# A change to a kernel

A Trainium2 kernel in Tile for eight cores. Each change is traced through the code before it is run; then its result is given, and at the end why.

## The inputs

From the reference program:

~~~python
D_MODEL = 1024
BATCH = 1
SEQ = 256
DEPTH = 2
HEAD_DIM = 64
N_MIXERS = 2
MOBA_HEADS = 16
MOBA_BLOCK = 256
MOBA_TOPK = 3
MOBA_Q_CHUNK = 32
DIL_GROUPS = ((128, 1), (512, 4), (2048, 16))
DIL_HEADS_PER_GROUP = 4
DIL_HEADS = DIL_HEADS_PER_GROUP * len(DIL_GROUPS)
DIL_BLOCK = 128
D_FF = 4 * D_MODEL
ROPE_THETA = 10000.0
LN_EPS = 1e-5
DEEPNORM_ALPHA = (2.0 * DEPTH) ** 0.25
DEEPNORM_BETA = (8.0 * DEPTH) ** -0.25
N_LAYERS_A = (DEPTH + N_MIXERS - 1) // N_MIXERS
N_LAYERS_B = DEPTH // N_MIXERS
kernel_name = "hybrid_moba_dilated_sqrelu_deepnorm"
_drawn_inputs = setup_float32
def setup_float32(seed: int = 0) -> dict:
    key = jax.random.key(0)
    ks = jax.random.split(key, 12)
    f32 = jnp.float32
    moba_w = MOBA_HEADS * HEAD_DIM
    dil_w = DIL_HEADS * HEAD_DIM
    x = jax.random.normal(ks[0], (BATCH, SEQ, D_MODEL), f32)
    moba_w_qkv = jax.random.normal(ks[1], (N_LAYERS_A, D_MODEL, 3 * moba_w), f32) * D_MODEL ** -0.5
    moba_w_o = jax.random.normal(ks[2], (N_LAYERS_A, moba_w, D_MODEL), f32) * (moba_w ** -0.5 * DEEPNORM_BETA)
    dil_w_qkv = jax.random.normal(ks[3], (N_LAYERS_B, D_MODEL, 3 * dil_w), f32) * D_MODEL ** -0.5
    dil_w_o = jax.random.normal(ks[4], (N_LAYERS_B, dil_w, D_MODEL), f32) * (dil_w ** -0.5 * DEEPNORM_BETA)
    mlp_w_in = jax.random.normal(ks[5], (DEPTH, D_MODEL, D_FF), f32) * D_MODEL ** -0.5
    mlp_w_out = jax.random.normal(ks[6], (DEPTH, D_FF, D_MODEL), f32) * (D_FF ** -0.5 * DEEPNORM_BETA)
    ln_mix_g = 1.0 + 0.02 * jax.random.normal(ks[7], (DEPTH, D_MODEL), f32)
    ln_mix_b = 0.02 * jax.random.normal(ks[8], (DEPTH, D_MODEL), f32)
    ln_mlp_g = 1.0 + 0.02 * jax.random.normal(ks[9], (DEPTH, D_MODEL), f32)
    ln_mlp_b = 0.02 * jax.random.normal(ks[10], (DEPTH, D_MODEL), f32)
    return {"x": x, "moba_w_qkv": moba_w_qkv, "moba_w_o": moba_w_o,
            "dil_w_qkv": dil_w_qkv, "dil_w_o": dil_w_o,
            "mlp_w_in": mlp_w_in, "mlp_w_out": mlp_w_out,
            "ln_mix_g": ln_mix_g, "ln_mix_b": ln_mix_b,
            "ln_mlp_g": ln_mlp_g, "ln_mlp_b": ln_mlp_b}
def setup_float32(seed=0):
    import zlib
    import numpy as np
    out = dict(_drawn_inputs(seed))
    spreads = {}
    factors = {}
    for name, (base, spread) in spreads.items():
        noise = np.random.default_rng([zlib.crc32(name.encode()), seed]).standard_normal(out[name].shape)
        drawn = base * np.exp(spread * noise) if base else spread * noise
        out[name] = __import__('jax').numpy.asarray(drawn.astype(out[name].dtype))
    for name, factor in factors.items():
        out[name] = (out[name] * factor).astype(out[name].dtype)
    return out
def setup_inputs():
    return {k: jnp.asarray(v).astype(jnp.bfloat16) for k, v in setup_float32(0).items()}
~~~

## The kernel

This version passes the check below. Parts that the changes do not touch are left out, as marked.

~~~python
import numpy as np
import ml_dtypes
import concourse.bass as bass
from concourse import mybir
BF = mybir.dt.bfloat16
F32 = mybir.dt.float32
ACT = mybir.ActivationFunctionType
ALU = mybir.AluOpType
AX = mybir.AxisListType
ALPHA = float((2.0 * 2) ** 0.25)
EPS = 1e-5
NEG = -1.0e30
D = 1024
def input_shard_spec():
    m = ("core_a", "core_b", "hbm")
    return {
        "mlp_w_in": (None, None, m),
        "mlp_w_out": (None, m, None),
    }
def _tables():
    inv = 1.0 / (10000.0 ** (np.arange(0, 64, 2, dtype=np.float32) / 64))
    ang = np.arange(256, dtype=np.float32)[:, None] * inv[None, :]
    cos, sin = np.cos(ang).T, np.sin(ang).T
    ident = np.eye(128)
# ... lines 25 to 38 left out
    blk = np.where(p[:, None] % 32 == p[None, :] % 32, 1.0 / D, 0.0).astype(np.float32)
    sel = np.where(np.arange(4)[:, None] == p[None, :] // 32, 1.0, 0.0).astype(ml_dtypes.bfloat16)
    return tabs, cs, mb, blk, sel
def kernel(tc, ins, outs):
# ... lines 43 to 45 left out
    PE, DV, SC, SP = nc.tensor, nc.vector, nc.scalar, nc.sync
# ... lines 47 to 50 left out
    blk_d = nc.inline_tensor(blk_np, name="blk")
    sel_d = nc.inline_tensor(sel_np, name="sel")
    ET = mybir.EngineType
# ... lines 54 to 57 left out
    ):
        uid = [0]
        def T(shape, dt=BF, name=None):
            uid[0] += 1
            return sb.tile(shape, dt, name=f"{name or 't'}{uid[0]}")
        def PS(bank, shape, dt=F32, name="p"):
            uid[0] += 1
            return pp.tile(shape, dt, name=f"{name}{uid[0]}", offset=2048 * bank)
        def gate(later, earlier):
            tc.add_manual_dep(
                later.ins, earlier.ins.name,
                mybir.DependencyInfo(mybir.DependencyClass.Sync, mybir.DependencyReason.DATA),
                reason="pace the load behind an exchange",
            )
        zero = T([128, 512], BF, "zero")
        DV.memset(zero[:], 0.0)
        scratch = PS(7, [128, 512])
        def warm(n, cols=512):
            for _ in range(n):
                PE.matmul(scratch[:, 0:cols], lhsT=zero[:, 0:128], rhs=zero[:, 0:cols], start=True, stop=True)
        tabs = T([128, 256], BF, "tabs")
        xs = T([128, 2, D], BF, "x")
        SP.dma_start(out=xs[:, 0, :], in_=x[0, 0:128, :])
        SC.dma_start(out=tabs[:], in_=tabs_d[:, :])
        SC.dma_start(out=xs[:, 1, :], in_=x[0, 128:256, :])
        cs = T([32, 512], BF, "cs")
        SC.dma_start(out=cs[:], in_=cs_d[:, :])
        pid = SP.partition_id()
        SC.preload_act_table_set("natural_log_exp_and_others")
        ident, tri = tabs[:, 0:128], tabs[:, 128:256]
        perm_t = T([128, 128], BF, "perm")
        perm = perm_t[:]
        rope = T([128, 512], BF, "rope")
        cosT, sinT = rope[:, 0:256], rope[:, 256:512]
        wqkv = ins["moba_w_qkv"][0].rearrange("(k p) f -> p k f", p=128)
        wA = []
        for t in (1, 0, 2):
            w = T([128, 8, 128], BF, "wA")
            for ks in ([slice(0, 4), slice(4, 8)] if t == 0 else [slice(0, 8)]):
                SP.dma_start(out=w[:, ks, :], in_=wqkv[:, ks, bass.ds(pid * 128 + 1024 * t, 128)])
            wA.append(w)
        wk, wq, wv = wA
        hx = T([128, 256], BF, "hx")
        SP.dma_start(
            out=hx[:],
            in_=x[0].rearrange("(t s) (c j) -> s c t j", s=8, c=4)[bass.ds(pid, 1)].rearrange("s c t j -> (s c) t j"),
        )
        sel = T([128, 128], BF, "sel")
        pc = T([128, 4, 2, 256], BF, "pc")
        nc.gpsimd.memset(sel[:], 0.0)
        nc.gpsimd.memset(pc[:], 0.0)
        nc.gpsimd.dma_start(out=sel[0:4, :], in_=sel_d[:, :])
        for i, nm in enumerate(("ln_mix_g", "ln_mix_b", "ln_mlp_g", "ln_mlp_b")):
            nc.gpsimd.dma_start(out=pc[0:4, i, :, :], in_=ins[nm].rearrange("l (c j) -> c l j", c=4))
        blk = T([128, 128], F32, "blk")
        woA = T([128, 8, D], BF, "woA")
        wo_v = ins["moba_w_o"][0].rearrange("(k p) f -> p k f", p=128)
        for i in range(4):
            SP.dma_start(out=woA[:, 2 * i:2 * i + 2, :], in_=wo_v[:, 2 * i:2 * i + 2, :])
        win = [T([128, 8, 512], BF, "win") for _ in range(2)]
        wout = [T([128, 4, D], BF, "wout") for _ in range(2)]
        def load_win(l, after, fs=(0, 1), parts=(0, 1)):
            v = ins["mlp_w_in"][l].rearrange("(k p) f -> p k f", p=128)
            for f in fs:
                for i in parts:
                    sl = slice(f + 4 * i, f + 4 * i + 3, 2)
                    d = SP.dma_start(out=win[l][:, sl, :], in_=v[:, sl, :])
                    gate(d, after)
        def load_wout(l, after, lo=0, hi=4):
            v = ins["mlp_w_out"][l].rearrange("(k p) f -> p k f", p=128)
            for i in range(lo, hi):
                d = SP.dma_start(out=wout[l][:, i, :], in_=v[:, i, :])
                gate(d, after)
        hi64 = (pid // 2) * 64
        half = pid % 2
        dqkv = ins["dil_w_qkv"][0].rearrange("(k p) f -> p k f", p=128)
        wB = T([128, 8, 9, 64], BF, "wB")
        WORD = [(1, 0), (1, 1), (0, 0), (0, 1), (1, 2), (0, 2), (2, 0), (2, 1), (2, 2)]
        def load_wB(lo, hi, after):
            for pos in range(lo, hi):
                t, g = WORD[pos]
                d = SP.dma_start(out=wB[:, :, pos, :], in_=dqkv[:, :, bass.ds(hi64 + 768 * t + 256 * g, 64)])
                gate(d, after)
        mb = T([128, 768], BF, "mb")
        woB1 = T([128, 4, D], BF, "woB1")
        woB2 = T([128, 2, D], BF, "woB2")
        dwo = ins["dil_w_o"][0].rearrange("(g h d) f -> g d h f", g=3, h=4)
        def load_B(after):
            load_win(1, after, (0,))
            SP.dma_start(out=woB1[0:64, :, :], in_=dwo[0])
            SP.dma_start(out=woB1[64:128, :, :], in_=dwo[1])
            for b_ in range(2):
                SP.dma_start(out=woB2[64 * b_:64 * b_ + 64, :, :], in_=dwo[2][:, b_::2, :])
        oA_s, oA_r = T([128, 8, 32], BF, "oAs"), T([128, 8, 32], BF, "oAr")
        oB_s, oB_r = T([128, 8, 2, 16], BF, "oBs"), T([128, 2, 8, 16], BF, "oBr")
        hT_s = [[T([128, 4, 32], BF, "hTs") for _ in range(2)] for _ in range(3)]
        hT_r = [[T([128, 2, 8, 32], BF, "hTr") for _ in range(4)] for _ in range(3)]
        pt_s = [[T([128, 8, 64], BF, "pts") for _ in range(4)] for _ in range(2)]
        pt_r = [[T([128, 8, 64], BF, "ptr") for _ in range(4)] for _ in range(2)]
        y_s, y_r = T([128, 256], BF, "ys"), T([32, 8, D], BF, "yr")
        rT_s = [T([128, 32], BF, "rTs") for _ in range(3)]
        rT_r = [T([128, 8, 32], BF, "rTr") for _ in range(3)]
        shared = [oA_r, oB_r, y_r] + sum(hT_r, []) + sum(pt_r, []) + rT_r
        NS = 25
        G = [list(range(8))]
        with tc.collective(replica_groups=G, shared_outs=[t[:] for t in shared], sems=NS) as cc:
            sem_i = [0]
            def xch2(pairs, pat):
                sem = cc.sems[sem_i[0]]
                sem_i[0] += 1
                kw = dict(rearrange=pat) if pat.split("->")[0].count("S") else dict(repeat=pat)
                inc = sum(cc.remote_dma_broadcast_einops(d, s_, remote_sem=sem, **kw) for d, s_ in pairs)
                cc.wait_inc(sem, inc, acquire=[d for d, _ in pairs])
            def xch(dst, src, pat):
                dst, src = (t[:] if not isinstance(t, bass.AP) else t for t in (dst, src))
                s = cc.sems[sem_i[0]]
                sem_i[0] += 1
                kw = dict(rearrange=pat) if pat.split("->")[0].count("S") else dict(repeat=pat)
                inc = cc.remote_dma_broadcast_einops(dst, src, remote_sem=s, **kw)
                cc.wait_inc(s, inc, acquire=[dst])
            warm(5)
            gbc = T([128, 3, 8, 32], BF, "gbc")
            DV.memset(gbc[:], 0.0)
# ... lines 181 to 190 left out
            sc_ = T([32, 2, 4, 32], BF, "ropesel")
            id32 = ident[0:32, 0:32]
            for b_ in range(4):
                DV.tensor_copy(sc_[:, 0, b_, :], id32)
                DV.tensor_scalar_mul(sc_[:, 1, b_, :], id32, 1.0 if b_ % 2 else -1.0)
            xT = T([128, 8, 256], BF, "xT")
            for t in range(2):
                for i, cp in enumerate((SC.copy, DV.tensor_copy)):
                    p = PS(2 * t + i, [128, 4, 128], BF)
                    for k in range(4):
                        PE.transpose(p[:, k, :], xs[:, t, 512 * i + 128 * k:512 * i + 128 * k + 128], ident)
                    cp(xT[:, 4 * i:4 * i + 4, 128 * t:128 * t + 128], p[:])
            p = PS(6, [128, 512])
            for i in range(2):
                PE.matmul(p[:, 256 * i:256 * i + 256], lhsT=sc_[:, i].rearrange("p b k -> p (b k)"), rhs=cs[:, 256 * i:256 * i + 256], start=True, stop=True)
            SC.copy(rope[:], p[:])
            pv_ = lambda ap: ap.rearrange("p (a b f) -> p a b f", b=2, f=32)
            for b_ in range(2):
                DV.tensor_copy(pv_(perm)[:, :, b_, :], pv_(ident)[:, :, 1 - b_, :])
            def proj(p, w):
                for k in range(8):
                    PE.matmul(p[:], lhsT=w[:, k, :], rhs=xT[:, k, :], start=(k == 0), stop=(k == 7))
            pK, pQ = PS(4, [128, 256]), PS(5, [128, 256])
            pKp, pQp = PS(6, [128, 256]), PS(0, [128, 256])
            rawk, rawq = T([128, 256], BF, "rawk"), T([128, 256], BF, "rawq")
            qr = T([128, 256], BF, "qr")
            proj(pK, wk)
            SC.copy(rawk[:], pK[:])
            warm(1)
            proj(pQ, wq)
            SC.activation(rawq[:], pQ[:], ACT.Copy, scale=0.125)
            PE.matmul(pKp[:], lhsT=perm, rhs=rawk[:], start=True, stop=True)
            tri3 = T([128, 384], BF, "tri3")
            DV.memset(tri3[:, 128:256], 0.0)
            DV.tensor_copy(tri3[:, 0:128], tri)
            DV.tensor_copy(tri3[:, 256:384], tri)
            SA = [[PS(2 + 2 * t + h, [128, 128 + 128 * t]) for h in range(2)] for t in range(2)]
            PE.matmul(pQp[:], lhsT=perm, rhs=rawq[:], start=True, stop=True)
            for t in range(2):
                for h in range(2):
                    PE.matmul(SA[t][h][:], lhsT=ident, rhs=tri3[:, 128 * t:128 + 256 * t], start=True, stop=False)
            def rot(dst, raw, pp_, cos, sin, t=None):
                rows, n = raw.shape[0], raw.shape[1]
                t1, t2 = T([rows, n], BF, "t1"), T([rows, n], BF, "t2")
                DV.tensor_mul(t1[:], raw, cos)
                DV.tensor_mul(t2[:], pp_, sin)
                if dst is not None:
                    DV.tensor_add(dst, t1[:], t2[:])
                return t1, t2
            kparts = rot(None, rawk[:], pKp[:], cosT, sinT)
            rot(qr[:], rawq[:], pQp[:], cosT, sinT)
            warm(2)
            for t in range(2):
                for h in range(2):
                    r0 = 64 * h
                    for i, kp in enumerate(kparts):
                        PE.matmul(SA[t][h][:], lhsT=qr[r0:r0 + 64, 128 * t:128 * t + 128], rhs=kp[r0:r0 + 64, 0:128 + 128 * t], start=False, stop=(i == 1), tile_position=(r0, 0))
            vA = T([128, 2, 128], BF, "vA")
            pV = PS(1, [128, 2, 128])
# ... lines 250 to 253 left out
            P_ = T([128, 2, 384], BF, "P")
            for t, (a, b) in enumerate(((0, 128), (128, 384))):
                for h in range(2):
                    DV.tensor_reduce(nm[:, h, t:t + 1], SA[t][h][:], axis=AX.X, op=ALU.max, negate=True)
                    SC.activation(P_[:, h, a:b], SA[t][h][:], ACT.Exp, bias=nm[:, h, t:t + 1])
            SC.copy(vA[:], pV[:])
            PTp = [PS(6, [128, 2, 128], BF), PS(0, [128, 2, 128], BF), PS(1, [128, 2, 128], BF)]
            PT = T([128, 6, 128], BF, "PT")
            Zp, Op = [PS(2, [128, 128]), PS(4, [128, 128])], [PS(3, [128, 128]), PS(5, [128, 128])]
            for h in range(2):
                PE.transpose(PTp[0][:, h, :], P_[:, h, 0:128], ident)
            DV.tensor_copy(PT[:, 0:2, :], PTp[0][:])
            warm(1)
            for h in range(2):
                for j in range(2):
                    PE.transpose(PTp[1 + h][:, j, :], P_[:, h, 128 + 128 * j:256 + 128 * j], ident)
                DV.tensor_copy(PT[:, 2 + 2 * h:4 + 2 * h, :], PTp[1 + h][:])
            par = T([128, 4, 2, 256], BF, "par")
            rZ = T([128, 256], F32, "rZ")
            oA_v = oA_s[:].rearrange("p s (h i) -> p h i s", h=2)
            for t in range(2):
                for dst, is_z in ((Zp[t], True), (Op[t], False)):
                    for h in range(2):
                        r0 = 64 * h
                        for j in range(t + 1):
                            blk_i = h if t == 0 else 2 + 2 * h + j
                            lt = ones[:, 0:64] if is_z else vA[:, j, r0:r0 + 64]
                            PE.matmul(dst[r0:r0 + 64, :], lhsT=lt, rhs=PT[:, blk_i, :], start=(j == 0), stop=(j == t), tile_position=(0, r0))
                cs_ = slice(128 * t, 128 * t + 128)
                SC.activation(rZ[:, cs_], Zp[t][:], ACT.Ln)
            for t in range(2):
                cs_ = slice(128 * t, 128 * t + 128)
                SC.activation(rZ[:, cs_], rZ[:, cs_], ACT.Exp, scale=-1.0)
                lastA = DV.tensor_mul(
                    oA_v[:, t], Op[t][:].rearrange("p (i s) -> p i s", s=8), rZ[:, cs_].rearrange("p (i s) -> p i s", s=8)
                )
            xch(oA_r, oA_s, "R p S f -> S p R f")
            for i in range(4):
                p = PS((6, 0, 1, 2)[i], [128, 512])
                PE.matmul(p[:], lhsT=sel[:], rhs=pc[:, i, :, :].rearrange("c l j -> c (l j)"), start=True, stop=True)
                SC.copy(par[:, i, :, :].rearrange("p l j -> p (l j)"), p[:])
            LN_ID = ((0, 0), (1, 0), (0, 1))
            gp = PS(4, [128, 3, 2, 2, 4])
            for n, (kind, li) in enumerate(LN_ID):
                for q in range(2):
                    for f in range(2):
                        PE.matmul(gp[:, n, q, f, :], lhsT=pc[:, 2 * kind + q, li, 128 * f:128 * f + 128], rhs=ident[:, 0:4], start=True, stop=True)
            warm(1)
            load_win(0, lastA)
            aI = T([128, 2, 128], BF, "aI")
            a_hi = float(np.float32(ALPHA).astype(ml_dtypes.bfloat16))
            DV.tensor_scalar_mul(aI[:, 0, :], ident, a_hi)
            DV.tensor_scalar_mul(aI[:, 1, :], ident, ALPHA - a_hi)
            col = T([128, 32], F32, "col")
            DV.tensor_reduce(col[:], ident.rearrange("p (c t) -> p t c", c=4), axis=AX.X, op=ALU.add)
            for c in range(4):
                DV.tensor_scalar_mul(blk[:, 32 * c:32 * c + 32], col[:], 1.0 / D)
            half_v = DV.partition_id() % 2
            half_s = SC.partition_id() % 2
            cosB, sinB = T([128, 256], BF, "cB"), T([128, 256], BF, "sB")
            cosq, sinq = T([128, 128], BF, "cq"), T([128, 128], BF, "sq")
            for d, s_ in ((cosB, cosT), (sinB, sinT)):
                DV.tensor_copy(d[:].rearrange("p (r t) -> p r t", r=8), s_.rearrange("p (t r) -> p r t", r=8))
            for d, s_ in ((cosq, cosT), (sinq, sinT)):
                DV.tensor_copy(d[:].rearrange("p (r i) -> p r i", r=8), s_[:, bass.ds(half_v * 128, 128)].rearrange("p (i r) -> p r i", r=8))
            for n in range(3):
                DV.tensor_copy(gbc[:, n, :, 0:2].rearrange("p (c f) q -> p c f q", f=2), gp[:, n].rearrange("p q f c -> p c f q"))
            ecol, emat = T([128, 1], BF, "ecol"), T([128, 128], BF, "emat")
            DV.tensor_add(ecol[:], ident[:, 2:3], ident[:, 3:4])
            DV.tensor_copy(emat[:], ecol[:].to_broadcast([128, 128]))
            def residual(zs, hprev, first=True):
                for f in range(2):
                    for i in range(2):
                        PE.matmul(zs[f][:], lhsT=aI[:, i, :], rhs=hprev[:, 128 * f:128 * f + 128], start=(first and i == 0), stop=(not first and i == 1))
            def stats_mm(p, st):
                for f in range(2):
                    PE.matmul(p, lhsT=blk[:], rhs=st[:, f, :], start=(f == 0), stop=(f == 1))
            gn, b_out = T([128, 256], BF, "gn"), par[:, 3, 1, :]
            DV.tensor_scalar_mul(gn[:], par[:, 2, 1, :], -1.0)
            class Out:
                def __init__(self, zs, mean_bank, sq_bank):
                    self.zs = zs
                    self.zg = T([128, 256], F32, "zg")
                    self.S, self.Q = T([128, 2], F32, "S"), T([128, 2], F32, "Q")
                    self.junk = T([128, 2, 128], BF, "junk")
                    self.mean, self.sq = PS(mean_bank, [128, 1])[:], PS(sq_bank, [128, 1])[:]
                def stats(self, f):
                    fs = slice(128 * f, 128 * f + 128)
                    DV.tensor_reduce(self.S[:, f:f + 1], self.zs[f][:], axis=AX.X, op=ALU.add)
                    SC.activation(self.junk[:, f, :], self.zs[f][:], ACT.Square, accum_out=self.Q[:, f:f + 1])
                    DV.tensor_mul(self.zg[:, fs], self.zs[f][:], gn[:, fs])
                def finish(self, eps_ap, dst):
                    sd, b, rs = (T([128, 1], F32, "lnsc") for _ in range(3))
                    for f in range(2):
                        for p, c in ((self.mean, self.S), (self.sq, self.Q)):
                            PE.matmul(p, lhsT=blk[:], rhs=c[:, f:f + 1], start=(f == 0), stop=(f == 1))
                    DV.scalar_tensor_tensor(b[:], self.mean, self.mean, eps_ap, ALU.mult, ALU.subtract, reverse1=True)
                    SC.activation(sd[:], self.sq, ACT.Sqrt, bias=b[:])
                    t1 = T([128, 256], F32, "lt1")
                    DV.scalar_tensor_tensor(t1[:], gn[:], self.mean, self.zg[:], ALU.mult, ALU.subtract)
                    DV.reciprocal(rs[:], sd[:])
                    DV.scalar_tensor_tensor(dst, t1[:], rs[:], b_out, ALU.mult, ALU.add)
            class Fold:
                def __init__(self, n, zs, st_bank, t_banks, eps_ap):
                    self.n, self.zs, self.st_bank = n, zs, st_bank
                    kind, li = LN_ID[n]
                    self.g, self.b = par[:, 2 * kind, li, :], par[:, 2 * kind + 1, li, :]
                    st = T([128, 2, 2], F32, "st")
                    junk = T([128, 2, 128], BF, "junk")
                    zg = T([128, 256], BF, "zg")
                    tp = [PS(b_, [128, 128], BF) for b_ in t_banks]
                    def S(f):
                        DV.tensor_reduce(st[:, f, 0:1], zs[f][:], axis=AX.X, op=ALU.add)
                    def Q(f):
                        SC.activation(junk[:, f, :], zs[f][:], ACT.Square, accum_out=st[:, f, 1:2])
                    def Z(f):
                        fs = slice(128 * f, 128 * f + 128)
                        DV.tensor_mul(zg[:, fs], zs[f][:], self.g[:, fs])
                        PE.transpose(tp[f][:], zg[:, fs], ident)
                    def send(f):
                        e = (SC.copy if f == 0 else DV.tensor_copy)(hT_s[n][f][:].rearrange("p c t -> p (c t)"), tp[f][:])
                        pairs = [(hT_r[n][2 * f + cp][:], hT_s[n][f][:, 2 * cp:2 * cp + 2, :]) for cp in range(2)]
                        for p_ in ([pairs] if f else [pairs[:1], pairs[1:]]):
                            xch2(p_, "R p c t -> S p c R t")
                        return e
                    self.st, self.eps_ap = st, eps_ap
                    def first():
                        Z(0)
                        S(0)
                        send(0)
                        Q(0)
                    def second():
                        Z(1)
                        S(1)
                        Q(1)
                        self.sent = send(1)
                    def both():
                        Z(0)
                        Z(1)
                        send(0)
                        Q(0)
                        S(1)
                        S(0)
                        Q(1)
                        self.sent = send(1)
                    self.first, self.second, self.both = first, second, both
                def scalars(self, want_rs):
# ... lines 401 to 416 left out
                    self.nv, self.nm, self.rs = nv, nm_, rs
                def rows(self, bank):
                    n = self.n
                    p = scratch[:, 0:32] if bank is None else PS(bank, [128, 32])[:]
                    PE.matmul(p, lhsT=sTx[n][0:32].rearrange("t c q -> t (c q)"), rhs=ident[0:32, 0:32], start=True, stop=True)
                    e = DV.tensor_copy(rT_s[n][:], p)
                    xch(rT_r[n], rT_s[n], "R p t -> S p R t")
                    return e
                def centred(self):
                    self.t1 = T([128, 256], F32, "ct")
                    for f in range(2):
                        fs = slice(128 * f, 128 * f + 128)
                        DV.scalar_tensor_tensor(self.t1[:, fs], self.zs[f][:], self.nm[:], self.g[:, fs], ALU.add, ALU.mult)
                def h(self, dt):
                    h = T([128, 256], dt, "h")
                    DV.scalar_tensor_tensor(h[:], self.t1[:], self.rs[:], self.b, ALU.mult, ALU.add)
                    return h
            def uv_mm(n, p, w, ks, r):
                for i, k in enumerate(ks):
                    PE.matmul(p[32 * i:32 * i + 32, :], lhsT=gbc[:, n, k, :], rhs=w[:, k, :], start=(r == 0), stop=(r == 1), tile_position=(0, 32 * i))
            def hT_chunk(n, k):
                c, f = k // 2, k % 2
                return hT_r[n][2 * f + c // 2][:, c % 2, :, :].rearrange("p r t -> p (r t)")
            KF = [[0, 2, 4, 6], [1, 3, 5, 7]]
            zA = [PS(3, [128, 128]), PS(5, [128, 128])]
            for R in range(8):
                for f in range(2):
                    for c in range(4):
                        PE.matmul(zA[f][32 * c:32 * c + 32, :], lhsT=oA_r[:, R, :], rhs=woA[:, R, 256 * c + 128 * f:256 * c + 128 * f + 128], start=(R == 0), stop=False, tile_position=(0, 32 * c))
            residual(zA, hx[:], False)
            warm(2)
            def mlp_uv(l, n, bank):
                uvp = PS(bank, [128, 512])
                uv_mm(n, uvp, win[l], KF[0], 0)
                return uvp, lambda: uv_mm(n, uvp, win[l], KF[1], 1)
            def mlp_fold(l, F, rows_bank, uvp, after_rows=None, after_p=None, nxt=None, late_uv=None, gap=None):
                n = F.n
                uvs = T([128, 512], BF, "uvs")
                F.scalars(False)
                if late_uv:
                    late_uv()
                SC.copy(uvs[:], uvp[:])
                if not nxt:
                    SC.preload_act_table_set("sqrt_and_others")
                a = T([128, 4, 256], BF, "a")
                up = [PS(b_, [128, 256]) for b_ in (0, 1, 2, 6)]
                def up_mm(j, k):
                    PE.matmul(up[j][:], lhsT=win[l][:, k, 128 * j:128 * j + 128], rhs=hT_chunk(n, k), start=(k == 0), stop=False)
                for k in (0, 2):
                    for j in range(4):
                        up_mm(j, k)
                ge = F.rows(rows_bank)
                F.centred()
                for j in range(4):
# ... lines 471 to 476 left out
                DV.tensor_scalar(ve[:], F.nv[:], -1.0, F.eps_ap, ALU.mult, ALU.add)
                DV.tensor_scalar_mul(va[:], ve[:], ALPHA)
                DV.tensor_scalar(epn[:], ve[:], ve[:], EPS, ALU.mult, ALU.mult)
                h32 = F.h(F32)
                hs = T([128, 2, 256], BF, "hs")
                DV.tensor_scalar_mul(hs[:, 0, :], h32[:], va[:])
                DV.scalar_tensor_tensor(hs[:, 1, :], h32[:], va[:], hs[:, 0, :], ALU.mult, ALU.subtract)
                rows = rT_r[n][:].rearrange("p r t -> p (r t)")
                for j in range(4):
                    for k in KF[1]:
                        up_mm(j, k)
                    PE.matmul(up[j][:], lhsT=uvs[:, 128 * j:128 * j + 128], rhs=rows, start=False, stop=True)
                    r = T([128, 256], F32, "r")
                    SC.activation(r[:], up[j][:], ACT.Relu)
                    DV.tensor_mul(a[:, j, :], r[:], r[:])
                po = [[PS(b_, [128, 256]) for b_ in bb] for bb in ((4, 5), (3, 0), (6, 4), (5, 3))]
                def mm_out(qs, js, cis=(0, 1)):
                    for j in js:
                        for q in qs:
                            f, cp = q // 2, q % 2
                            for ci in cis:
                                m = 2 * (2 * cp + ci) + f
                                PE.matmul(po[q][ci][:], lhsT=wout[l][:, j, 128 * m:128 * m + 128], rhs=a[:, j, :], start=(j == 0), stop=(j == 3))
                def piece(q):
                    dv = pt_s[l][q][:].rearrange("p s (c t) -> p c s t", c=2)
                    s8_ = lambda ap: ap.rearrange("p (s t) -> p s t", s=8)
                    r = DV.tensor_copy(dv[:, 0], s8_(po[q][0][:]))
                    SC.copy(dv[:, 1], s8_(po[q][1][:]))
                    xch(pt_r[l][q], pt_s[l][q], "R p S f -> S p R f")
                    if after_p:
                        after_p(q, r)
                mm_out([0, 1], range(3))
                for q in range(2):
                    mm_out([q], [3])
                    piece(q)
                zs = [PS(1, [128, 128]), PS(2, [128, 128])]
                for q in range(2, 4):
                    for ci in range(2):
                        mm_out([q], range(4), (ci,))
                    piece(q)
                for f in range(2):
                    for i in range(2):
                        PE.matmul(zs[f][:], lhsT=ident, rhs=hs[:, i, 128 * f:128 * f + 128], start=(i == 0), stop=False)
                G_ = Fold(nxt, zs, 0, (6, 4), epn[:]) if nxt else Out(zs, 0, 7)
                for f in range(2):
                    for cp in range(2):
                        if f == 1 and cp == 0 and nxt:
                            warm(1)
                            G_.first()
                        for R in range(8):
                            PE.matmul(zs[f][64 * cp:64 * cp + 64, :], lhsT=pt_r[l][2 * f + cp][:, R, :], rhs=ident, start=False, stop=(R == 7), tile_position=(0, 64 * cp))
                    if not nxt:
                        G_.stats(f)
                if gap:
                    G_.gap = gap()
                if nxt:
                    G_.second()
                    return G_
                return G_, epn
            F0 = Fold(0, zA, None, (6, 1), epst[:])
            F0.both()
            load_wout(0, F0.sent, 0, 1)
            pre, late = mlp_uv(0, 0, 4)
            def rows0(ge):
                load_wout(0, ge, 1, 4)
                load_wB(0, 4, ge)
            wBf = wB[:].rearrange("p k b f -> p k (b f)")
            uvk, uvv = T([128, 384], BF, "uvk"), T([128, 192], BF, "uvv")
            def gap0():
                uvp1 = PS(5, [128, 384])
                for r in range(2):
                    uv_mm(1, uvp1, wBf[:, :, 0:384], KF[r], r)
                return uvp1
            F1 = mlp_fold(0, F0, None, pre, rows0, lambda q, i: load_wB(*((4, 5), (5, 6), (6, 6), (6, 7))[q], i), nxt=1, late_uv=late, gap=gap0)
            load_wB(7, 8, F1.sent)
            SP.dma_start(
                out=mb[:],
                in_=mb_d[:, :, :, :].rearrange("h q g k -> h q (g k)")[bass.ds(half, 1)].rearrange("h q k -> (h q) k"),
            )
            pk = [PS(b_, [128, 256]) for b_ in (6, 4, 0)]
            pv = [PS(1 + t, [128, 192]) for t in range(2)]
            uvp2 = PS(6, [128, 192])
            def kqproj(i, ks):
                for k in ks:
                    PE.matmul(pk[i][:], lhsT=wBf[:, k, 128 * i:128 * i + 128], rhs=hT_chunk(1, k), start=(k == 0), stop=False)
            rows1 = rT_r[1][:].rearrange("p r t -> p (r t)")
            def kqfin(i):
                PE.matmul(pk[i][:], lhsT=uvk[:, 128 * i:128 * i + 128], rhs=rows1, start=False, stop=True)
            def vmm(t, ks):
                for k in ks:
                    PE.matmul(pv[t][:], lhsT=hT_chunk(1, k)[:, 128 * t:128 * t + 128], rhs=wBf[:, k, 384:576], start=(k == 0), stop=False)
            kqproj(0, KF[0][0:2])
            F1.scalars(True)
            SC.copy(uvk[:], F1.gap[:])
            kqproj(0, KF[0][2:])
            kqproj(1, KF[0])
# ... lines 573 to 594 left out
            SG = [SB01[:, 0:256], SB01[:, 512:768], SB2[:]]
# ... lines 596 to 653 left out
            PB = T([128, 3, 256], BF, "PB")
            PTB = T([128, 3, 2, 128], BF, "PTB")
# ... lines 656 to 658 left out
            OB, ZB = PS(3, [128, 2, 128]), PS(1, [128, 128])
# ... lines 660 to 707 left out
            PIECES = [(0, 0, 4), (1, 0, 2), (1, 2, 4)]
            for i, c0, c1 in PIECES:
# ... lines 710 to 713 left out
                for c in range(c0, c1):
                    frm = slice(32 * c + 16 * i, 32 * c + 16 * i + 16)
                    inc += cc.remote_dma_broadcast_einops(y_r[to, :, 256 * c:256 * c + 256], y_s[frm], remote_sem=s_y, repeat="R p f -> S p R f")
                cc.wait_inc(s_y, inc, acquire=[y_r[to, :, 256 * c0:256 * c1]])
        ov = out[0].rearrange("(t r) f -> t r f", r=8)
        for i, c0, c1 in PIECES:
# ... lines 720 to 725 left out
~~~

## The check

Each version is built for the chip and then run in the instruction-level simulator with its race detector on. The run must end, and the outputs must be finite and agree with the reference within bounds. A version can fail by a data race, a semaphore race, a deadlock, NaN or inf, wrong values, a read of memory that it has not written, or a refusal by the build. The simulator fills memory that was never written with NaN and refuses most reads of bytes that still belong to an earlier tile. Tile gives a tile its slot at its first write; tiles of one tag take their slots in the order in which the code first writes them, while other ready work may be reordered; a deadlock over slots is found when the kernel is built. The race detector takes semaphore waits and drains, with what follows from them, as order. Queue order serves between TensorE's matmuls and transposes, except in the row-tile case below; on another engine it does not order a compute instruction's write after an earlier compute instruction's read, whatever the distance. It also counts as data races, when nothing orders them, two engines on one PSUM bank and 32-partition quadrant, reads included; two matmuls from different row tiles of one tiling mode into one bank and quadrant; and two Pool instructions in which different Q7 cores both read or both write the same 16 partitions, the cores being counted from each operand's start partition. A wait on an engine's compute instruction covers its earlier compute instructions. Most reads of SBUF or PSUM bytes last written under another tensor's name are refused, padding included.

## Change 1, to the kernel above

~~~diff
--- before.py
+++ after.py
@@ -110,10 +110,8 @@
         for i, nm in enumerate(("ln_mix_g", "ln_mix_b", "ln_mlp_g", "ln_mlp_b")):
             nc.gpsimd.dma_start(out=pc[0:4, i, :, :], in_=ins[nm].rearrange("l (c j) -> c l j", c=4))
         blk = T([128, 128], F32, "blk")
-        woA = T([128, 8, D], BF, "woA")
-        wo_v = ins["moba_w_o"][0].rearrange("(k p) f -> p k f", p=128)
-        for i in range(4):
-            SP.dma_start(out=woA[:, 2 * i:2 * i + 2, :], in_=wo_v[:, 2 * i:2 * i + 2, :])
+        woA = T([128, D], BF, "woA")
+        SP.dma_start(out=woA[:], in_=ins["moba_w_o"][0][bass.ds(pid * 128, 128), :])
         win = [T([128, 8, 512], BF, "win") for _ in range(2)]
         wout = [T([128, 4, D], BF, "wout") for _ in range(2)]
         def load_win(l, after, fs=(0, 1), parts=(0, 1)):
@@ -122,12 +120,16 @@
                 for i in parts:
                     sl = slice(f + 4 * i, f + 4 * i + 3, 2)
                     d = SP.dma_start(out=win[l][:, sl, :], in_=v[:, sl, :])
-                    gate(d, after)
+                    if after is not None:
+                        gate(d, after)
         def load_wout(l, after, lo=0, hi=4):
             v = ins["mlp_w_out"][l].rearrange("(k p) f -> p k f", p=128)
             for i in range(lo, hi):
                 d = SP.dma_start(out=wout[l][:, i, :], in_=v[:, i, :])
-                gate(d, after)
+                if after is not None:
+                    gate(d, after)
+        load_win(0, None)
+        load_wout(0, None, 0, 3)
         hi64 = (pid // 2) * 64
         half = pid % 2
         dqkv = ins["dil_w_qkv"][0].rearrange("(k p) f -> p k f", p=128)
@@ -148,16 +150,16 @@
             SP.dma_start(out=woB1[64:128, :, :], in_=dwo[1])
             for b_ in range(2):
                 SP.dma_start(out=woB2[64 * b_:64 * b_ + 64, :, :], in_=dwo[2][:, b_::2, :])
-        oA_s, oA_r = T([128, 8, 32], BF, "oAs"), T([128, 8, 32], BF, "oAr")
+        oA = T([128, 8, 32], BF, "oA")
         oB_s, oB_r = T([128, 8, 2, 16], BF, "oBs"), T([128, 2, 8, 16], BF, "oBr")
         hT_s = [[T([128, 4, 32], BF, "hTs") for _ in range(2)] for _ in range(3)]
         hT_r = [[T([128, 2, 8, 32], BF, "hTr") for _ in range(4)] for _ in range(3)]
-        pt_s = [[T([128, 8, 64], BF, "pts") for _ in range(4)] for _ in range(2)]
-        pt_r = [[T([128, 8, 64], BF, "ptr") for _ in range(4)] for _ in range(2)]
+        pt_s = [[T([128, 8, 64], BF, "pts") for _ in range(4)] for _ in range(3)]
+        pt_r = [[T([128, 8, 64], BF, "ptr") for _ in range(4)] for _ in range(3)]
         y_s, y_r = T([128, 256], BF, "ys"), T([32, 8, D], BF, "yr")
         rT_s = [T([128, 32], BF, "rTs") for _ in range(3)]
         rT_r = [T([128, 8, 32], BF, "rTr") for _ in range(3)]
-        shared = [oA_r, oB_r, y_r] + sum(hT_r, []) + sum(pt_r, []) + rT_r
+        shared = [oB_r, y_r] + sum(hT_r, []) + sum(pt_r, []) + rT_r
         NS = 25
         G = [list(range(8))]
         with tc.collective(replica_groups=G, shared_outs=[t[:] for t in shared], sems=NS) as cc:
@@ -207,6 +209,14 @@
             pv_ = lambda ap: ap.rearrange("p (a b f) -> p a b f", b=2, f=32)
             for b_ in range(2):
                 DV.tensor_copy(pv_(perm)[:, :, b_, :], pv_(ident)[:, :, 1 - b_, :])
+            aI = T([128, 2, 128], BF, "aI")
+            a_hi = float(np.float32(ALPHA).astype(ml_dtypes.bfloat16))
+            DV.tensor_scalar_mul(aI[:, 0, :], ident, a_hi)
+            DV.tensor_scalar_mul(aI[:, 1, :], ident, ALPHA - a_hi)
+            col = T([128, 32], F32, "col")
+            DV.tensor_reduce(col[:], ident.rearrange("p (c t) -> p t c", c=4), axis=AX.X, op=ALU.add)
+            for c in range(4):
+                DV.tensor_scalar_mul(blk[:, 32 * c:32 * c + 32], col[:], 1.0 / D)
             def proj(p, w):
                 for k in range(8):
                     PE.matmul(p[:], lhsT=w[:, k, :], rhs=xT[:, k, :], start=(k == 0), stop=(k == 7))
@@ -239,7 +249,13 @@
                 return t1, t2
             kparts = rot(None, rawk[:], pKp[:], cosT, sinT)
             rot(qr[:], rawq[:], pQp[:], cosT, sinT)
-            warm(2)
+            par = T([128, 4, 2, 256], BF, "par")
+            def par_in(i, bank):
+                p = PS(bank, [128, 512])
+                PE.matmul(p[:], lhsT=sel[:], rhs=pc[:, i, :, :].rearrange("c l j -> c (l j)"), start=True, stop=True)
+                SC.copy(par[:, i, :, :].rearrange("p l j -> p (l j)"), p[:])
+            warm(1)
+            par_in(0, 1)
             for t in range(2):
                 for h in range(2):
                     r0 = 64 * h
@@ -268,9 +284,8 @@
                 for j in range(2):
                     PE.transpose(PTp[1 + h][:, j, :], P_[:, h, 128 + 128 * j:256 + 128 * j], ident)
                 DV.tensor_copy(PT[:, 2 + 2 * h:4 + 2 * h, :], PTp[1 + h][:])
-            par = T([128, 4, 2, 256], BF, "par")
             rZ = T([128, 256], F32, "rZ")
-            oA_v = oA_s[:].rearrange("p s (h i) -> p h i s", h=2)
+            oA_v = oA[:].rearrange("p s (h i) -> p h i s", h=2)
             for t in range(2):
                 for dst, is_z in ((Zp[t], True), (Op[t], False)):
                     for h in range(2):
@@ -287,40 +302,15 @@
                 lastA = DV.tensor_mul(
                     oA_v[:, t], Op[t][:].rearrange("p (i s) -> p i s", s=8), rZ[:, cs_].rearrange("p (i s) -> p i s", s=8)
                 )
-            xch(oA_r, oA_s, "R p S f -> S p R f")
-            for i in range(4):
-                p = PS((6, 0, 1, 2)[i], [128, 512])
-                PE.matmul(p[:], lhsT=sel[:], rhs=pc[:, i, :, :].rearrange("c l j -> c (l j)"), start=True, stop=True)
-                SC.copy(par[:, i, :, :].rearrange("p l j -> p (l j)"), p[:])
             LN_ID = ((0, 0), (1, 0), (0, 1))
             gp = PS(4, [128, 3, 2, 2, 4])
             for n, (kind, li) in enumerate(LN_ID):
                 for q in range(2):
                     for f in range(2):
                         PE.matmul(gp[:, n, q, f, :], lhsT=pc[:, 2 * kind + q, li, 128 * f:128 * f + 128], rhs=ident[:, 0:4], start=True, stop=True)
-            warm(1)
-            load_win(0, lastA)
-            aI = T([128, 2, 128], BF, "aI")
-            a_hi = float(np.float32(ALPHA).astype(ml_dtypes.bfloat16))
-            DV.tensor_scalar_mul(aI[:, 0, :], ident, a_hi)
-            DV.tensor_scalar_mul(aI[:, 1, :], ident, ALPHA - a_hi)
-            col = T([128, 32], F32, "col")
-            DV.tensor_reduce(col[:], ident.rearrange("p (c t) -> p t c", c=4), axis=AX.X, op=ALU.add)
-            for c in range(4):
-                DV.tensor_scalar_mul(blk[:, 32 * c:32 * c + 32], col[:], 1.0 / D)
-            half_v = DV.partition_id() % 2
-            half_s = SC.partition_id() % 2
-            cosB, sinB = T([128, 256], BF, "cB"), T([128, 256], BF, "sB")
-            cosq, sinq = T([128, 128], BF, "cq"), T([128, 128], BF, "sq")
-            for d, s_ in ((cosB, cosT), (sinB, sinT)):
-                DV.tensor_copy(d[:].rearrange("p (r t) -> p r t", r=8), s_.rearrange("p (t r) -> p r t", r=8))
-            for d, s_ in ((cosq, cosT), (sinq, sinT)):
-                DV.tensor_copy(d[:].rearrange("p (r i) -> p r i", r=8), s_[:, bass.ds(half_v * 128, 128)].rearrange("p (i r) -> p r i", r=8))
+            par_in(1, 2)
             for n in range(3):
                 DV.tensor_copy(gbc[:, n, :, 0:2].rearrange("p (c f) q -> p c f q", f=2), gp[:, n].rearrange("p q f c -> p c f q"))
-            ecol, emat = T([128, 1], BF, "ecol"), T([128, 128], BF, "emat")
-            DV.tensor_add(ecol[:], ident[:, 2:3], ident[:, 3:4])
-            DV.tensor_copy(emat[:], ecol[:].to_broadcast([128, 128]))
             def residual(zs, hprev, first=True):
                 for f in range(2):
                     for i in range(2):
@@ -328,8 +318,6 @@
             def stats_mm(p, st):
                 for f in range(2):
                     PE.matmul(p, lhsT=blk[:], rhs=st[:, f, :], start=(f == 0), stop=(f == 1))
-            gn, b_out = T([128, 256], BF, "gn"), par[:, 3, 1, :]
-            DV.tensor_scalar_mul(gn[:], par[:, 2, 1, :], -1.0)
             class Out:
                 def __init__(self, zs, mean_bank, sq_bank):
                     self.zs = zs
@@ -439,12 +427,20 @@
                 return hT_r[n][2 * f + c // 2][:, c % 2, :, :].rearrange("p r t -> p (r t)")
             KF = [[0, 2, 4, 6], [1, 3, 5, 7]]
             zA = [PS(3, [128, 128]), PS(5, [128, 128])]
-            for R in range(8):
-                for f in range(2):
-                    for c in range(4):
-                        PE.matmul(zA[f][32 * c:32 * c + 32, :], lhsT=oA_r[:, R, :], rhs=woA[:, R, 256 * c + 128 * f:256 * c + 128 * f + 128], start=(R == 0), stop=False, tile_position=(0, 32 * c))
-            residual(zA, hx[:], False)
-            warm(2)
+            def piece(l, po, q, after_p=None):
+                dv = pt_s[l][q][:].rearrange("p s (c t) -> p c s t", c=2)
+                s8_ = lambda ap: ap.rearrange("p (s t) -> p s t", s=8)
+                r = DV.tensor_copy(dv[:, 0], s8_(po[q][0][:]))
+                SC.copy(dv[:, 1], s8_(po[q][1][:]))
+                if q:
+                    xch2([(pt_r[l][i][:], pt_s[l][i][:]) for i in ((0, 1) if q == 1 else (q,))], "R p S f -> S p R f")
+                if after_p:
+                    after_p(q, r)
+                return r
+            def sum_pieces(l, zs, f, cps=(0, 1)):
+                for cp in cps:
+                    for R in range(8):
+                        PE.matmul(zs[f][64 * cp:64 * cp + 64, :], lhsT=pt_r[l][2 * f + cp][:, R, :], rhs=ident, start=False, stop=(R == 7), tile_position=(0, 64 * cp))
             def mlp_uv(l, n, bank):
                 uvp = PS(bank, [128, 512])
                 uv_mm(n, uvp, win[l], KF[0], 0)
@@ -497,23 +493,15 @@
                             for ci in cis:
                                 m = 2 * (2 * cp + ci) + f
                                 PE.matmul(po[q][ci][:], lhsT=wout[l][:, j, 128 * m:128 * m + 128], rhs=a[:, j, :], start=(j == 0), stop=(j == 3))
-                def piece(q):
-                    dv = pt_s[l][q][:].rearrange("p s (c t) -> p c s t", c=2)
-                    s8_ = lambda ap: ap.rearrange("p (s t) -> p s t", s=8)
-                    r = DV.tensor_copy(dv[:, 0], s8_(po[q][0][:]))
-                    SC.copy(dv[:, 1], s8_(po[q][1][:]))
-                    xch(pt_r[l][q], pt_s[l][q], "R p S f -> S p R f")
-                    if after_p:
-                        after_p(q, r)
                 mm_out([0, 1], range(3))
                 for q in range(2):
                     mm_out([q], [3])
-                    piece(q)
+                    piece(l, po, q, after_p)
                 zs = [PS(1, [128, 128]), PS(2, [128, 128])]
                 for q in range(2, 4):
                     for ci in range(2):
                         mm_out([q], range(4), (ci,))
-                    piece(q)
+                    piece(l, po, q, after_p)
                 for f in range(2):
                     for i in range(2):
                         PE.matmul(zs[f][:], lhsT=ident, rhs=hs[:, i, 128 * f:128 * f + 128], start=(i == 0), stop=False)
@@ -523,8 +511,7 @@
                         if f == 1 and cp == 0 and nxt:
                             warm(1)
                             G_.first()
-                        for R in range(8):
-                            PE.matmul(zs[f][64 * cp:64 * cp + 64, :], lhsT=pt_r[l][2 * f + cp][:, R, :], rhs=ident, start=False, stop=(R == 7), tile_position=(0, 64 * cp))
+                        sum_pieces(l, zs, f, (cp,))
                     if not nxt:
                         G_.stats(f)
                 if gap:
@@ -533,12 +520,41 @@
                     G_.second()
                     return G_
                 return G_, epn
+            poA = [[PS(b_, [128, 256]) if b_ != 7 else scratch[:, 0:256] for b_ in bb] for bb in ((6, 0), (1, 2), (7, 6), (0, 1))]
+            oAf = oA[:].rearrange("p s t -> p (s t)")
+            for q in range(4):
+                f, cp = q // 2, q % 2
+                for ci in range(2):
+                    m = 2 * (2 * cp + ci) + f
+                    PE.matmul(poA[q][ci][:], lhsT=woA[:, 128 * m:128 * m + 128], rhs=oAf, start=True, stop=True)
+                sentA = piece(2, poA, q)
+                if q == 2:
+                    pre, late = mlp_uv(0, 0, 4)
+            late()
+            residual(zA, hx[:])
             F0 = Fold(0, zA, None, (6, 1), epst[:])
-            F0.both()
-            load_wout(0, F0.sent, 0, 1)
-            pre, late = mlp_uv(0, 0, 4)
+            load_wout(0, sentA, 3, 4)
+            par_in(2, 2)
+            par_in(3, 0)
+            warm(1)
+            sum_pieces(2, zA, 0)
+            F0.first()
+            sum_pieces(2, zA, 1)
+            F0.second()
+            half_v = DV.partition_id() % 2
+            half_s = SC.partition_id() % 2
+            cosB, sinB = T([128, 256], BF, "cB"), T([128, 256], BF, "sB")
+            cosq, sinq = T([128, 128], BF, "cq"), T([128, 128], BF, "sq")
+            for d, s_ in ((cosB, cosT), (sinB, sinT)):
+                DV.tensor_copy(d[:].rearrange("p (r t) -> p r t", r=8), s_.rearrange("p (t r) -> p r t", r=8))
+            for d, s_ in ((cosq, cosT), (sinq, sinT)):
+                DV.tensor_copy(d[:].rearrange("p (r i) -> p r i", r=8), s_[:, bass.ds(half_v * 128, 128)].rearrange("p (i r) -> p r i", r=8))
+            ecol, emat = T([128, 1], BF, "ecol"), T([128, 128], BF, "emat")
+            DV.tensor_add(ecol[:], ident[:, 2:3], ident[:, 3:4])
+            DV.tensor_copy(emat[:], ecol[:].to_broadcast([128, 128]))
+            gn, b_out = T([128, 256], BF, "gn"), par[:, 3, 1, :]
+            DV.tensor_scalar_mul(gn[:], par[:, 2, 1, :], -1.0)
             def rows0(ge):
-                load_wout(0, ge, 1, 4)
                 load_wB(0, 4, ge)
             wBf = wB[:].rearrange("p k b f -> p k (b f)")
             uvk, uvv = T([128, 384], BF, "uvk"), T([128, 192], BF, "uvv")
@@ -547,7 +563,7 @@
                 for r in range(2):
                     uv_mm(1, uvp1, wBf[:, :, 0:384], KF[r], r)
                 return uvp1
-            F1 = mlp_fold(0, F0, None, pre, rows0, lambda q, i: load_wB(*((4, 5), (5, 6), (6, 6), (6, 7))[q], i), nxt=1, late_uv=late, gap=gap0)
+            F1 = mlp_fold(0, F0, None, pre, rows0, lambda q, i: load_wB(*((4, 5), (5, 6), (6, 6), (6, 7))[q], i), nxt=1, gap=gap0)
             load_wB(7, 8, F1.sent)
             SP.dma_start(
                 out=mb[:],
~~~

### Trace

1. Hunks in order.
 - `woA` becomes [128, D], loaded from rows `pid * 128`.
 - `gate` becomes conditional. `load_win(0, None)` and `load_wout(0, None, 0, 3)` come early.
 - `oA` replaces `oA_s`/`oA_r`; `pt_s`/`pt_r` get a third set; `oA_r` leaves `shared`.
 - `aI`, `col` and `blk` fills move up.
 - `par_in` is added: bank 1 early, bank 2 before the `gbc` copies, banks 2 and 0 later.
 - The `oA` exchange and the four-trip `par` loop go; `half_v`, `cosB`, `cosq`, `emat`, `gn` move down.
 - `piece` and `sum_pieces` become shared; pieces 0 and 1 share one semaphore.
 - `poA` uses banks (6,0), (1,2), (7,6), (0,1). `F0` uses `first`/`second`. `late_uv=late` goes.

2. Weights. The load takes `ins["moba_w_o"][0][bass.ds(pid * 128, 128), :]`. Q, K and V are sliced at `pid * 128 + 1024 * t`, so a core holds two heads, and `Op` puts head h at rows 64h. Attention rows p therefore pair with output-weight rows pid*128+p. `moba_w_o` is not in `input_shard_spec`, so the full tensor is there. `pid` is SP's own value and SP issues the DMA.

3. Early loads. `win` and `wout` exist before the two calls. `win[0]` slices f+4i and f+4i+2 for f, i in {0,1} are {0,2}, {4,6}, {1,3}, {5,7}: all eight. `wout[0]` gets 0, 1, 2 early and 3 from `load_wout(0, sentA, 3, 4)`; `rows0` no longer loads any. All four are written before `mm_out`. `sentA` is the returned `DV.tensor_copy`, so `.ins` exists. That copy precedes the gated DMA in the program, and it needs only `poA[3][0]`, nothing behind that DMA.

4. Space. `woA` falls from 16 KiB to 2 KiB per partition; the third `pt` sets add 8 × 1 KiB; `oA_r` drops 512 B. The total shrinks.

5. Are 25 semaphores still enough? Before: one for `oA`, 4 per layer for pieces, so 1 + 8 = 9. After: pieces use `if q:`, so q=1, 2, 3 make 3 per layer, times three layers = 9. Each Fold takes 2 + 1 in both `both` and `first`/`second`. The sum is unchanged, and `sem_i` never reuses one.

6. Does piece 0 leave unsent? At q=0 the two copies into `pt_s[l][0]` run and nothing is sent. At q=1 the pair list covers i = 0 and 1, with `inc` summed over both broadcasts and both destinations acquired. At q=2 and q=3 one pair each. `xch2` sees an S on the left and chooses `rearrange`. All `pt_r` sets are in `shared` via `sum(pt_r, [])`, and each set is received once, so no remote write overtakes a read of an older value.

7. Layout of `oA`. `oA_v[:, t]` has [p, i, s] and writes `oA[p, s, 16t+i]` from token 128t+8i+s, that is token 8(16t+i)+s. `oAf` column 32s+t' is token 8t'+s. `piece` splits 256 columns into s=8, t=32 and stores `pt_s[p, s, 32c+t]`. Core S gets token residue S.

8. Layout of the sum. For q=3, ci=1: f=1, cp=1, m = 2*3+1 = 7, features 896..1023 = 256*3+128. `sum_pieces` writes `zA[1][64:128]`, whose rows 32..63 of that half are ci=1, so partition 96+t holds c=3, j=128..255. `hx` has partition 32c+t and column j. For q=0, ci=0: m=0, rows 0..31, j=0..127. Both agree. Eight R trips add all cores' partial products once.

9. Accumulation flags. `residual(zA, hx[:])` has `first=True`: start at i=0, no stop. It covers all 128 partitions and 128 columns, so every quadrant's bits are cleared then set. `sum_pieces` uses `start=False`, stop at R=7 for each 64-row half. Per the Trainium skill's PSUM page, a matmul without first_mm adds where the bit is set; no other start touches banks 3 and 5 in between (`par_in` uses 2 and 0, `warm` 7, the transpose in `first` 6). All these matmuls have K=128, one row tile.

10. Bank handovers. `par_in(0, 1)`: bank 1 last held an xT transpose; `pV` comes next and waits for the `SC.copy`. `par_in(1, 2)` follows `Zp[0]`, read by Ln. `poA`: 6 and 1 after `PTp`, 0 after `PTp[1]`, 2 after `par_in(1, 2)`. q=2's bank-6 tile follows q=0's reads; q=3's banks 0 and 1 follow q=0's and q=1's reads. Then `tp` takes 6 and 1, `par_in(2, 2)` and `par_in(3, 0)` take 2 and 0. Each is a new tile whose slot needs the earlier one's release, in code order, with no cycle: no earlier tile has a reader that needs a later one.

11. `scratch[:, 0:256]` as `poA[2][0]`. It is the same tile `warm` writes, so bytes and name agree; the DV read is a tracked access, and the later `warm(1)` waits for it. Indexing a view with `[:]` is an ordinary slice; `ident[0:32, 0:32]` slices a view likewise. Within each `piece`, DV and ScalarE read different banks: 6/0, 1/2, 7/6, 0/1.

12. Does `pre` run too soon? `mlp_uv(0, 0, 4)` reads `gbc`, filled from `gp` (bank 4) earlier, and `win[0]`, loaded early. `gp`'s last reader is that fill, then `uvp` takes bank 4. KF[0] starts in four quadrants; `late()` adds KF[1] with stop, before `uvs` copies it. Column tiles with one row range, different quadrants. With `late_uv` absent, its `None` default skips the second call.

13. Moved names. `par` 0 and 1 are filled before `F0`, which needs exactly those. `par` 2 and 3 precede `gn` and F1. `Out` reads `gn` and `b_out` by closure, only when layer 1 runs. `aI` and `blk` need `tabs`, loaded before. `Fold.__init__` as printed touches none of `emat`, `cosB`, `half_v`. The omitted parts of `scalars` and `mlp_fold` run after all these definitions.

14. `F0.first()` then `second()`: `first` reads `zA[0]` after both its halves have stopped; `second` reads `zA[1]` and sets `sent`. DV and ScalarE both read one zA bank, and Tile orders such pairs within a tensor. `sentA` and `piece` returns fit `after_p(q, r)` with indices 0..3.

15. Precision. Partials over eight cores are rounded to bf16 before an fp32 PSUM sum, and the MLP partials are rounded in the same place; the error is of bf16 size on a term added to 1.41·x. Small against any bf16 bound.

16. Weighing: no fault was found. The riskiest new access is the `sum_pieces(2, zA, …)` read of `pt_r[2]`, closed by `xch2`'s summed `inc` and acquire, with the semaphore count held at 25. Left is the omitted code. The forecast is a pass.

Verdict before the run: it passes the check (chance of passing: 86 in 100).

### Result

The version passed the check.

## Why change 1 passed

A near version deadlocked:

~~~text
concourse.bass_interp.DeadlockException: Deadlock detected!
Tile p132_431 (needed by I-446, InstMatmult from kernel.py::529) is waiting for a slot of tag 'offset=14336 bytes=2048 bufs=1 align_bytes=32' of pool 'ps' (bufs=1); all of that tag's slots are held by p2_104.
If the tiles on a line above must be live at the same time, raise bufs= for their tag or give some of them another tag.
If tiles on the same bytes must be live at the same time, give one of them other bytes, for example with offset= or a larger ring window.
Core 0, ins I-447, InstMatmult from kernel.py::529 deadlocked waiting for instruction I-446, InstMatmult from kernel.py::529 to start in instruction I-447
[cut]
~~~

From that version to this one:

~~~diff
--- before.py
+++ after.py
@@ -521,5 +521,5 @@
                     return G_
                 return G_, epn
-            poA = [[PS(b_, [128, 256]) for b_ in bb] for bb in ((6, 0), (1, 2), (7, 6), (0, 1))]
+            poA = [[PS(b_, [128, 256]) if b_ != 7 else scratch[:, 0:256] for b_ in bb] for bb in ((6, 0), (1, 2), (7, 6), (0, 1))]
             oAf = oA[:].rearrange("p s t -> p (s t)")
             for q in range(4):
~~~

The place closest to breaking is bank 7 in `poA`. `scratch = PS(7, [128, 512])` takes `uid` 2, so it is the message's `p2_104`. It stays live: after the `poA` loop come `warm(1)` before `sum_pieces(2, zA, 0)`, another `warm(1)` in `mlp_fold`, and `F.rows(rows_bank)` with `None`, which writes `scratch[:, 0:32]`.

The near version called `PS(7, ...)` there, a second tile on the same bytes. The message names tag `offset=14336`, which is 7 × 2048, with `bufs=1`, and says the slot of `p132_431` is held by `p2_104`. That slot frees only after the last access to `scratch`, and printed accesses lie further on in the PE program, behind I-446. I-447 in turn waits for I-446 to start. The build finds this cycle, so no program results.

The passing line uses `scratch[:, 0:256]` for bank 7. That is a view of the tile already holding the slot, so no slot is asked for. The 256 fp32 columns fit in its 512. `piece` reads it through DV under the same tile, and the next `warm(1)` is ordered behind that read as an ordinary dependency.

The deciding rule, one tile per slot until its release, comes from the message.

On a chip. No chip run of this version is shown, and a pass in the simulator leaves that open.

The trace in hindsight. The forecast was right. Step 11 decided it: "It is the same tile `warm` writes, so bytes and name agree". It tested name, bytes and the DV read there, but never asked what a separate bank-7 tile would do, which is the fault the near version shows. Step 10 walked the slots of banks 6, 0, 1 and 2 and left bank 7 to step 11.



Step 13 leaned on left-out parts of `scalars` and `mlp_fold`, and step 15 guessed at the bounds. The pass settles both in the simulator. It also settles the semaphore count of step 5, which holds on recount: 1 + 8 = 9 before, 3 × 3 = 9 after.

To carry over. When a change puts a new PSUM tile on a fixed bank of a one-slot pool, look for any tile on that bank that is still accessed later in the program. A view of that live tile needs no slot, while a second tile there can deadlock.
